# A change to a kernel

A Trainium2 kernel in raw Bass. Each change is traced through the code before it is run; then its result is given, and at the end why.

## The inputs

From the reference program:

~~~python
D_MODEL = 1024
BATCH = 1
SEQ = 256
DEPTH = 2
MOBA_HEADS = 8
HEAD_DIM = D_MODEL // MOBA_HEADS
ROT_DIM = HEAD_DIM // 4
ROPE_THETA = 500000.0
MOBA_BLOCK = 256
MOBA_TOPK = 3
MOBA_Q_CHUNK = 32
DSA_HEADS = 8
DSA_KV_HEADS = 2
DSA_TOPK_MAX = 256
DSA_Q_CHUNK = 128
IDX_HEADS = 8
IDX_DIM = 64
IDX_ROT_DIM = IDX_DIM // 4
D_FF = -(-8 * D_MODEL // (3 * 256)) * 256
MOBA_W = MOBA_HEADS * HEAD_DIM
DSA_QW = DSA_HEADS * HEAD_DIM
DSA_KVW = DSA_KV_HEADS * HEAD_DIM
IDX_QW = IDX_HEADS * IDX_DIM
IN_SIZES = (MOBA_W, MOBA_W, MOBA_W, DSA_QW, DSA_KVW, DSA_KVW, IDX_QW, IDX_DIM, IDX_HEADS, D_MODEL, D_MODEL)
N_IN = 3 * MOBA_W + DSA_QW + 2 * DSA_KVW + IDX_QW + IDX_DIM + IDX_HEADS + 2 * D_MODEL
N_MOD = 6
NORM_EPS = 1e-6
NEG_INF = -1e30
kernel_name = "hybrid_moba_dsa_gated_block"
_drawn_inputs = setup_inputs
def setup_inputs(seed: int = 0) -> dict:
    key = jax.random.key(seed)
    ks = jax.random.split(key, 16)
    f32 = jnp.float32
    x = jax.random.normal(ks[0], (BATCH, SEQ, D_MODEL), f32)
    c = jax.random.normal(ks[1], (BATCH, D_MODEL), f32)
    offset = jax.random.randint(ks[2], (BATCH, 1), 0, 4096, dtype=jnp.int32)
    positions = (offset + jnp.arange(SEQ, dtype=jnp.int32)[None, :]).astype(jnp.int32)
    def nrm(k, shape, fan_in):
        return jax.random.normal(k, shape, f32) * (fan_in ** -0.5)
    def gain(k):
        return 1.0 + 0.05 * jax.random.normal(k, (DEPTH, D_MODEL), f32)
    return {
        "x": x,
        "c": c,
        "positions": positions,
        "w_ada": nrm(ks[3], (DEPTH, D_MODEL, N_MOD * D_MODEL), D_MODEL),
        "b_ada": 0.01 * jax.random.normal(ks[4], (DEPTH, N_MOD * D_MODEL), f32),
        "g_pre_mix": gain(ks[5]),
        "g_post_mix": gain(ks[6]),
        "w_in": nrm(ks[7], (DEPTH, D_MODEL, N_IN), D_MODEL),
        "w_out": nrm(ks[8], (DEPTH, D_MODEL, D_MODEL), D_MODEL),
        "g_pre_ffn": gain(ks[9]),
        "g_post_ffn": gain(ks[10]),
        "w_gate": nrm(ks[11], (DEPTH, D_MODEL, D_FF), D_MODEL),
        "w_up": nrm(ks[12], (DEPTH, D_MODEL, D_FF), D_MODEL),
        "w_down": nrm(ks[13], (DEPTH, D_FF, D_MODEL), D_FF),
    }
def setup_inputs(seed=0):
    import zlib
    import numpy as np
    out = dict(_drawn_inputs(seed))
    spreads = {}
    factors = {}
    for name, (base, spread) in spreads.items():
        noise = np.random.default_rng([zlib.crc32(name.encode()), seed]).standard_normal(out[name].shape)
        drawn = base * np.exp(spread * noise) if base else spread * noise
        out[name] = __import__('jax').numpy.asarray(drawn.astype(out[name].dtype))
    for name, factor in factors.items():
        out[name] = (out[name] * factor).astype(out[name].dtype)
    return out
~~~

## The kernel

This version passes the check below. Parts that the changes do not touch are left out, as marked.

~~~python
from contextlib import ExitStack
import numpy as np
import concourse.bass as bass
from concourse import mybir
P = 128
D = 1024
SEQ = 256
DEPTH = 2
TT = SEQ // P
KT = D // P
DH = 128
HALF = DH // 4 // 2
# ... lines 13 to 17 left out
EPS = 1e-6
# ... lines 19 to 26 left out
N_CHUNK = 15
# ... lines 28 to 30 left out
N_FF = FF // 256
# ... lines 32 to 39 left out
FIRST_ORDER = (("scale", 0), ("unit", 0), ("shift", 0), ("shift", 1), ("unit", 1),
               ("scale", 1), ("shift", 2), ("shift", 3), ("unit", 2),
               ("scale", 2), ("shift", 4), ("shift", 5), ("scale", 3), ("shift", 6), ("shift", 7),
# ... lines 43 to 61 left out
def two_pi_parts():
    rest, parts = 2 * np.pi, []
    for low in (9, 21, 33, 45):
        part = np.floor(rest * 2.0 ** low) / 2.0 ** low
        parts.append(float(part))
        rest -= part
    return parts
RSQRT_BITS = float(0x5F3759DF - 2 ** 22 - 2 ** 31)
# ... lines 70 to 73 left out
    | {s: [u + RING for u in chunk_units(0, s - 1)] for s in range(4, N_CHUNK + 1)} \
    | {N_CHUNK + 1: [OUT_UNIT + RING]}
MADE = [p for l in range(DEPTH) for p in (
    (l, GT1), (l, SC2), (l, SH2), (l, GT2), (l + 1, SC1), (l + 1, SH1))][:PARTS * DEPTH - 2]
MIX_PIECES = {1: (2, 0)} | {s: (1, 1) for s in (2, 3, 4)} | {s: (1, 0) for s in (5, 6, 7)} \
    | {s: (1, 1) for s in range(8, 14)} | {14: (1, 0)}
FIRST_PIECES = MIX_PIECES | {1: (0, 0), 9: (2, 1), 13: (2, 1)}
MIX_TABLES = ((8, 12), (5, 11))
def mix_pieces(l, s):
    return (MIX_PIECES | {1: (1, 0), 2: (2, 1)} if l else FIRST_PIECES).get(s, (0, 0))
TOP_STEPS = range(5, 5 + N_TOP // 16)
def ffn_pieces(l):
    if l + 1 < DEPTH:
        return (0, 2, 3, 3, 3, 3, 3, 3, 2, 2, 0), (4, 8)
    return (1, 1, 1, 1, 1, 1, 1, 1, 0, 0, 0), (9,)
def up_splits(j):
# ... lines 90 to 96 stand in the diff
    return n + 1 if n < TT else TT + 2 * (n - TT) + half + 1
def last_norm(n):
    return max((m for m in range(n) if NORMS[m][3] == NORMS[n][3]), default=None)
ATTENDED = [(dsa, h + b) for dsa, h in HEAD_CHUNKS for b in range(1 + dsa)]
HEADS = len(ATTENDED)
def hybrid_decoder_trunk(nc, x_in, c_in, const_in, c_row, scale_first, shift_first, w_ada, b_ada, gains, w_stream, out):
    with ExitStack() as ctx:
        def sb(name, shape, dt=F32):
            return ctx.enter_context(nc.sbuf_tensor(name, shape, dt))
        def sem(name):
            return ctx.enter_context(nc.semaphore(name))
        ps = ctx.enter_context(nc.psum_tensor("ps", [P, 8, 512], F32))
        QKT, SCO, PTB, OUT = 4, 5, 6, 7
        sb("to_whole_kilobytes", [P, 96])
        minus = sb("minus", [P, P], F32R)
# ... lines 112 to 115 left out
        x = sb("x", [P, TT, D])
        t_hi = sb("t_hi", [P, KT, SEQ], F32R)
# ... lines 118 to 120 left out
        mixed = sb("mixed", [P, TT, D])
        wide_t = sb("wide_t", [P, 4, D])
        scale_t, shift_t, gate_t, acc = (wide_t[:, i, :] for i in range(4))
        tables = (gate_t, scale_t, shift_t)
        pj = sb("pj", [P, 3, TT, 512])
        hbuf = pj[:, :, :, :].rearrange("p b t n -> p b (t n)")
        junk = hbuf[:, 2, :]
# ... lines 128 to 147 left out
        cols = const[:, P:P + 3 * KT].rearrange("p (a k) -> p a k", a=3)
# ... lines 149 to 165 left out
        ssq = sb("ssq", [P, TT, 2])
        rstd = sb("rstd", [P, TT])
        rms = sb("rms", [P, TT, 2])
        base = sb("base", [P, TT])
        root = sb("root", [P, TT])
# ... lines 171 to 181 left out
        s_x = sem("x_landed")
        s_raw = [sem(f"raw_landed{i}") for i in range(RAW)]
        s_ada = [sem(f"ada_landed{i}") for i in range(ADA_RING)]
        s_bias = [sem(f"bias_landed{i}") for i in range(3)]
        s_scale_in = [sem(f"first_scale_block_landed{i}") for i in range(2)]
        s_shift_in = [sem(f"first_shift_block_landed{i}") for i in range(4)]
        s_gain = sem("gain_landed")
        s_out = sem("out_stored")
        s_zero = sem("sum_zeroed")
        s_shift = sem("shift_table")
        s_reduced = sem("modulation_reduced")
        s_ang = sem("angles")
        s_rope_t = sem("rotary_tables")
        s_pool = sem("pool_chain")
        s_rstd = sem("rstd_ready")
# ... lines 197 to 202 stand in the diff
        s_sin = sem("sines")
        s_hi = sem("hi_split")
        s_pj = sem("pj_copied")
        s_iqk = sem("index_qk_copied")
        s_qkT = sem("qkT_copied")
        s_relu = sem("logits_rectified")
        s_exp = sem("exp_done")
        s_pT = sem("probT_copied")
        s_act_hi = sem("act_hi_split")
        s_block_hi = sem("first_block_of_h_hi_split")
        s_sq = sem("squares_summed")
        s_silu = sem("silu_done")
        s_lo = sem("lo_split")
        s_roped = sem("roped")
        s_iacc = sem("index_summed")
# ... lines 218 to 226 left out
        s_dve = sem("dve_chain")
# ... lines 228 to 236 left out
        s_turn = sem("act_turned")
# ... lines 238 to 253 left out
        N_MM, N_ROPE, N_QT, N_TURN, N_SPLIT = 2 * N_CHUNK, N_CHUNK, N_CHUNK - 2, 12 + 2 * N_FF, 12 + 2 * N_FF
# ... lines 255 to 262 left out
        def turn_no(kind, i):
            return {"h1": -4, "mix": 0, "h2": 4, "m": 8}[kind] + i + 1
# ... lines 265 to 270 left out
        def block_no(l, kind):
            return 2 * l + (1 if kind == "h2" else 0)
# ... lines 273 to 276 left out
        def vhead(c, b=0):
            dsa, h = HEAD_CHUNKS[c - FIRST_HEAD]
            return ATTENDED.index((dsa, h + b))
        def last_head(c):
            return vhead(c, 1 if is_pair(c) else 0)
        used_units = [[chunk_units(l, c)[0] for c in range(N_CHUNK) if c != 1] + [OUT_UNIT + i for i in range(KT // 2 - 1)]
                      + sorted([up_unit(j) for j in range(N_FF)] + [down_unit(j) for j in range(N_FF - 1)])
                      for l in range(DEPTH)]
        N_USED = len(used_units[0])
        def y_no(l, mid, t, half=1):
            return 2 * (4 * l + (0 if mid else 2) + t) + half + 1
        def xup_no(l, mid, t, half=1):
            return 2 * (4 * l + (0 if mid else 2) + t) + half + 1
        def wait_rstd(eng, n):
            eng.wait_ge(s_rstd, n + 1)
        def wait_multiplied(eng, U):
            l, u = U // UNITS, U % UNITS
            if u in used_units[l]:
                eng.wait_ge(s_used, l * N_USED + used_units[l].index(u) + 1)
            elif u < OUT_UNIT:
                c = [chunk_units(l, c)[-1] for c in range(N_CHUNK)].index(u)
# ... lines 298 to 302 left out
            else:
                j = [up_unit(j) + 1 for j in range(N_FF)].index(u)
# ... lines 305 to 307 left out
        def _(sp):
            pieces = [0]
            def load_unit(l, u):
                U = l * UNITS + u
                if U >= DEPTH * UNITS:
# ... lines 313 to 317 left out
            def load_pieces(count):
                for _ in range(count):
# ... lines 320 to 325 left out
                    sp.dma_start(dst, w_ada[l, k * P:(k + 1) * P, part * D:(part + 1) * D]).then_inc(landed, 16)
# ... lines 327 to 331 left out
            for kind, i in FIRST_ORDER:
                if kind == "unit":
                    load_unit(0, i)
                elif kind == "mask":
                    sp.dma_start(causal, const_in[:, N_FIRST:]).then_inc(s_mask, 16)
                elif kind == "scale":
# ... lines 338 to 345 left out
            for l in range(DEPTH):
                if l:
                    for u in range(RAW, RING):
                        load_unit(l, u)
                    load_pieces(sum(mix_pieces(l, 1)))
                for s in range(2, N_CHUNK + 2):
                    for half in range(2):
                        for u in SPLITS[s][:-1] if half == 0 else SPLITS[s][-1:]:
                            load_unit(l, u)
                        load_pieces(mix_pieces(l, s)[half])
# ... lines 356 to 372 left out
        def _(pool):
            links = [0]
            def link(ins):
                ins.then_inc(s_pool, 1)
                links[0] += 1
                pool.wait_ge(s_pool, links[0])
            zeroed = [0]
            def seed(buf, l, part, landed):
# ... lines 381 to 383 left out
                pool.dma_start(buf[0:1, :], b_ada[l:l + 1, part * D:(part + 1) * D]).then_inc(landed, 16)
            def reduce(n, i):
                pool.wait_ge(s_adause, KT * (n + 1))
                for half in range(2):
                    cols = slice(512 * half, 512 * half + 512)
                    nc.gpsimd.partition_all_reduce(acc[:, cols], tables[i][:, cols], P,
                                                   bass.bass_isa.ReduceOp.add).then_inc(s_reduced, 1)
                    pool.wait_ge(s_reduced, 2 * n + half + 1)
            def finish(n, i, l, which):
                reduce(n, i)
                pool.dma_start(tables[i][:, :], gains[which, l:l + 1, :].broadcast_to([P, D])).then_inc(s_gain, 16)
# ... lines 395 to 401 left out
            nc.gpsimd.tensor_scalar(ang[:, 1, 0, :], ang[:, 0, 0, :], posf[:, 0:1], None, ALU.mult).then_inc(s_woken, 1)
            pool.wait_ge(s_woken, 2)
            pool.wait_ge(s_const, 16)
            link(nc.gpsimd.tensor_copy(posf[:, :], pos))
            th, turns, r, quarter, high, low, part = (ang[:, i] for i in range(7))
            for t in range(TT):
                ins = nc.gpsimd.tensor_scalar(th[:, t, :], inv_freq, posf[:, t:t + 1], None, ALU.mult)
            link(ins)
            link(nc.gpsimd.tensor_scalar(turns, th, 1.0 / (2 * np.pi), ROUND, ALU.mult, ALU.add))
            link(nc.gpsimd.tensor_scalar(turns, turns, -ROUND, None, ALU.add))
            link(nc.gpsimd.tensor_scalar(high, turns, ROUND * 2.0 ** 11, None, ALU.add))
            link(nc.gpsimd.tensor_scalar(high, high, -ROUND * 2.0 ** 11, None, ALU.add))
            link(nc.gpsimd.tensor_tensor(low, turns, high, ALU.subtract))
            parts = two_pi_parts()
            for which, i in ((high, 0), (low, 0), (high, 1), (low, 1), (high, 2), (low, 2), (high, 3)):
                link(nc.gpsimd.tensor_scalar(part, which, parts[i], None, ALU.mult))
                link(nc.gpsimd.tensor_tensor(r, th if which is high and i == 0 else r, part, ALU.subtract))
            link(nc.gpsimd.tensor_scalar(r, r, PI_IN, -PI_IN, ALU.min, ALU.max))
            link(nc.gpsimd.tensor_scalar(quarter, r, np.pi / 2, None, ALU.add))
            link(nc.gpsimd.tensor_scalar(turns, quarter, np.pi, -2 * np.pi, ALU.is_gt, ALU.mult))
            link(nc.gpsimd.tensor_tensor(quarter, quarter, turns, ALU.add))
# ... lines 423 to 425 left out
            for w, c_t, s_t, step in ((HALF, cos_t, sin_t, 1), (IHALF, icos_t, isin_t, HALF // IHALF)):
# ... lines 427 to 429 left out
                ins = nc.gpsimd.tensor_scalar(s_t[:, :, w:], sine[:, :, ::step], -1.0, None, ALU.mult)
# ... lines 431 to 433 left out
            for l in range(DEPTH):
# ... lines 435 to 437 left out
                seed(gate_t, l, GT1, s_bias[0])
                if l:
                    pool.wait_ge(s_h, 8 * l)
                seed(scale_t, l, SC2, s_bias[1])
# ... lines 442 to 447 left out
                more = l + 1 < DEPTH
                pool.wait_ge(s_xup, xup_no(l, True, 1))
                seed(gate_t, l, GT2, s_bias[0])
                if more:
                    pool.wait_ge(s_h, 8 * l + 4)
                    seed(scale_t, l + 1, SC1, s_bias[1])
# ... lines 454 to 461 left out
        def _(act):
            def split_hi(l, u, part=None):
                U = l * UNITS + u
                if U >= DEPTH * UNITS:
# ... lines 466 to 471 left out
                if part:
                    a = n // 2
                    nc.scalar.activation(w_hi[:, U % RING, 0:a], raw[:, U % RAW, 0:a], ACT.Copy).then_inc(part, 1)
                nc.scalar.activation(w_hi[:, U % RING, a:n], raw[:, U % RAW, a:n], ACT.Copy).then_inc(s_hi, 1)
            def copy_chunk(l, c, t):
                act.wait_ge(s_mm, l * N_MM + mm_no(c, t))
                src = ps[:, chunk_bank(l, c, t), :]
                if c < 2 and l:
                    act.wait_ge(s_turn, l * N_TURN + turn_no("h1", 3))
                if c == 0:
                    nc.scalar.activation(kiw[:, t, :], src[:, 0:SMALL], ACT.Copy)
                    nc.scalar.activation(pj[:, 1, t, 0:HALF_QI], src[:, SMALL:FIRST_COLS[0]], ACT.Copy).then_inc(s_pj, 1)
                    return
                dst = pj[:, c % 3, t, :]
                if c == 1:
                    nc.scalar.activation(dst[:, HALF_QI:2 * HALF_QI], src[:, 0:HALF_QI], ACT.Copy).then_inc(s_pj, 1)
# ... lines 488 to 494 left out
                if c == 2:
                    nc.scalar.activation(dst[:, 0:256], src[:, 0:256], ACT.Copy)
                    nc.scalar.activation(vb[:, t, :], src[:, 256:512], ACT.Copy).then_inc(s_pj, 1)
                elif not is_pair(c):
                    nc.scalar.activation(dst[:, 0:384], src[:, 0:384], ACT.Copy)
                    nc.scalar.activation(dst[:, 384:512], src[:, 384:512], ACT.Tanh, scale=0.5).then_inc(s_pj, 1)
                else:
                    d = dst.rearrange("p (h a n) -> p h a n", h=2, a=2)
                    q = src.rearrange("p (h a n) -> p h a n", h=2, a=2)
                    nc.scalar.activation(d[:, :, 0, :], q[:, :, 0, :], ACT.Copy)
                    nc.scalar.activation(d[:, :, 1, :], q[:, :, 1, :], ACT.Tanh, scale=0.5).then_inc(s_pj, 1)
            def softmax_exp(l, v):
# ... lines 507 to 512 left out
                nc.scalar.activation(prob[:, 0:P], sx[:, 0:P], ACT.Exp, bias=nmax[:, v % 2, 0:1], scale=-1.0,
                                     accum_out=rsum[:, v % 2, 0:1])
                nc.scalar.activation(prob[:, P:3 * P], sx[:, P:3 * P], ACT.Exp, bias=nmax[:, v % 2, 1:2], scale=-1.0,
                                     accum_out=rsum[:, v % 2, 1:2]).then_inc(s_exp, 1)
            def copy_probT(l, v):
# ... lines 518 to 522 left out
                nc.scalar.activation(probT, ps[:, PTB, 0:3 * P], ACT.Copy).then_inc(s_pT, 1)
            def copy_qkT(l, c):
                act.wait_ge(s_qT, l * N_QT + c - 1)
                if c == 2:
                    nc.scalar.activation(kbT[:, :], ps[:, QKT, :], ACT.Copy).then_inc(s_qkT, 1)
# ... lines 528 to 530 left out
                nc.scalar.activation(qkT[:, :], ps[:, QKT, :], ACT.Copy).then_inc(s_qkT, 1)
            def copy_index(l):
                act.wait_ge(s_iT, l * 3 + 1)
                nc.scalar.activation(kiT[:, :], ps[:, OUT, 0:SEQ], ACT.Copy).then_inc(s_iqk, 1)
                for i, bank in enumerate((QKT, PTB)):
                    act.wait_ge(s_iT, l * 3 + 2 + i)
                    nc.scalar.activation(region[:, 512 * i:512 * i + 512], ps[:, bank, :], ACT.Copy).then_inc(s_iqk, 1)
            def rectify(l, i):
                act.wait_ge(s_logit, 4 * l + i + 1)
                if i:
                    act.wait_ge(s_iacc, 4 * l + i)
                for b, bank in enumerate((SCO, OUT)):
                    ins = nc.scalar.activation(relu[:, b, :], ps[:, bank, 0:3 * P], ACT.Relu, scale=float(IDH) ** -0.5)
                ins.then_inc(s_relu, 1)
            def act_hi(l, kind, i, dst, src):
                act.wait_ge(s_turn, l * N_TURN + turn_no(kind, i))
                nc.scalar.activation(dst, src, ACT.Copy).then_inc(s_act_hi, 1)
            def h_hi(l, kind, t, halves=(0, 1)):
                for i in halves:
# ... lines 550 to 557 stand in the diff
                for i in range(2):
                    act.wait_ge(s_taken, 4 * l + (2 if kind == "h2" else 0) + i - 1)
                    nc.scalar.activation(t_lo[:, 4 * i:4 * i + 4, 0:P], ps[:, PTB + i, :].rearrange("p (k n) -> p k n", k=4),
                                         ACT.Copy).then_inc(s_act_lo, 1)
            def mix_hi(l, i):
                act_hi(l, "mix", i, mix_at(m_hi, t_hi, i), ps[:, QKT, :].rearrange("p (k n) -> p k n", k=4))
            def m_hi_split(l, j, t):
                if j > 1:
                    wait_multiplied(act, l * UNITS + down_unit(j - 2))
                act_hi(l, "m", 2 * j + t, m_hi[:, j % 2, :, t * P:(t + 1) * P],
                       ps[:, PTB + t, 0:256].rearrange("p (k n) -> p k n", k=2))
            def sum_squares(n):
                l, mid, of, t = NORMS[n]
                if l < 0:
                    act.wait_ge(s_x, 16)
                if n > 1:
                    wait_rstd(act, last_norm(n))
                if n:
                    act.wait_ge(s_sq, squares(n - 1))
                if l < 0:
                    nc.scalar.activation(ps[:, 0:2, :].rearrange("p b n -> p (b n)"), x[:, t, :], ACT.Square,
                                         scale=(2.0 * D) ** -0.5, accum_out=ssq[:, t, 0:1]).then_inc(s_sq, 1)
                    return
                for half in range(2):
                    cols = slice(512 * half, 512 * half + 512)
                    if of == "y":
                        act.wait_ge(s_y, y_no(l, mid, t, half))
# ... lines 585 to 597 stand in the diff
                if count == 0:
                    act.wait_ge(s_ones, 1)
                else:
                    act.wait_ge(s_called, count)
                nc.scalar.activation(called[:, :], ones[:, 0:1], ACT.Sqrt).then_inc(s_called, 1)
            def border(l, mid):
                to, kind = (l, "h2") if mid else (l + 1, "h1")
                own = [n for n, norm in enumerate(NORMS) if norm[:2] == (l, mid)]
                for n in own:
                    if l >= 0 and NORMS[n][2:] == ("x", 1):
                        if not mid:
                            h_hi(to, kind, 0)
                        h_rest(to, kind)
                    sum_squares(n)
                if l >= 0 and to < DEPTH:
                    h_hi(to, kind, 1)
            def first_hi(k):
# ... lines 615 to 617 left out
                nc.scalar.activation(ffn_m[:, k % 2, :], ps[:, QKT + k % 4, 0:SEQ], ACT.Identity,
                                     bias=first_shift[:, 1, k:k + 1], scale=first_scale[:, k:k + 1]).then_inc(s_first_h, 1)
                act.wait_ge(s_first_h, k + 1)
                nc.scalar.activation(t_hi[:, k, :], ffn_m[:, k % 2, :], ACT.Copy).then_inc(s_first_hi, 1)
            def copy_rows(p):
                act.wait_ge(s_rows, p + 1)
                nc.scalar.activation(scale_rows[p % 2], ps[:, QKT + 2 * p % 4, 2 * P:4 * P], ACT.Copy).then_inc(s_rows_sb, 1)
# ... lines 625 to 627 left out
            nc.scalar.activation(cs_wide, cs[:, :].rearrange("p (k o) -> p k o", o=1).broadcast_to([P, KT, 32]),
                                 ACT.Copy).then_inc(s_cs_wide, 1)
            sum_squares(0)
            wait_rstd(act, 0)
            nc.scalar.activation(hbuf[:, 0, :], x[:, 0, :], ACT.Copy, scale=rstd[:, 0:1]).then_inc(s_xn, 1)
            copy_rows(0)
            act.wait_ge(s_c_wide, 1)
            nc.scalar.activation(c_rows, ps[:, PTB:PTB + 2, :].rearrange("p b n -> p (b n)"), ACT.Silu).then_inc(s_c_rows, 1)
# ... lines 636 to 653 left out
            nc.scalar.activation(minus[:, :], ident, ACT.Copy, scale=-1.0).then_inc(s_minus, 1)
            for l in range(DEPTH):
# ... lines 656 to 740 left out
        def _(dve):
            links = [0]
            def link(ins):
                ins.then_inc(s_dve, 1)
                links[0] += 1
                dve.wait_ge(s_dve, links[0])
            def split_lo(l, u, part=None, made=None):
                U = l * UNITS + u
                if U >= DEPTH * UNITS:
# ... lines 750 to 752 left out
                if part:
                    a = n // 2
                    dve.wait_ge(part, u - RAW + 1)
                    nc.vector.tensor_tensor(w_lo[:, U % RING, 0:a], raw[:, U % RAW, 0:a],
                                            w_hi[:, U % RING, 0:a].bitcast(F32), ALU.subtract).then_inc(made, 1)
                dve.wait_ge(s_hi, U + 1)
                nc.vector.tensor_tensor(w_lo[:, U % RING, a:n], raw[:, U % RAW, a:n],
                                        w_hi[:, U % RING, a:n].bitcast(F32), ALU.subtract).then_inc(s_lo, 1)
            def split_lo_half(l, u, half):
                U = l * UNITS + u
                cols = slice(half * UNIT // 2, (half + 1) * UNIT // 2)
                dve.wait_ge(s_hi, U + 1)
                ins = nc.vector.tensor_tensor(w_lo[:, U % RING, cols], raw[:, U % RAW, cols],
                                              w_hi[:, U % RING, cols].bitcast(F32), ALU.subtract)
                if half:
                    ins.then_inc(s_lo, 1)
            pieces = [0]
            def add_pieces(many):
                for _ in range(many):
# ... lines 772 to 780 left out
                    nc.vector.scalar_tensor_tensor(out=buf[:, :], in0=src, scalar=cs[:, k:k + 1],
                                                   in1=buf[:, :], op0=ALU.mult, op1=ALU.add).then_inc(s_adause, 1)
                    pieces[0] += 1
            def first_rms():
                tiles = [(rms[:, t, 0:1], rstd[:, t:t + 1], rms[:, t, 1:2], ssq[:, t, 0:1]) for t in range(TT)]
                done = [0, 0]
                def linked(t, ins):
                    ins.then_inc(s_dve, 1)
                    links[0] += 1
                    done[t] = links[0]
                for t, (u, y, e, sq) in enumerate(tiles):
                    linked(t, nc.vector.tensor_scalar(u, sq, EPS / 2, None, ALU.add))
                for t, (u, y, e, sq) in enumerate(tiles):
                    dve.wait_ge(s_dve, done[t])
                    linked(t, nc.vector.tensor_scalar(y.bitcast(I32), u.bitcast(I32), -0.5, RSQRT_BITS, ALU.mult, ALU.add))
                for step in range(NEWTON):
                    for t, (u, y, e, sq) in enumerate(tiles):
                        dve.wait_ge(s_dve, done[t])
                        linked(t, nc.vector.scalar_tensor_tensor(out=e, in0=y, scalar=u, in1=y, op0=ALU.mult, op1=ALU.mult))
                    for t, (u, y, e, sq) in enumerate(tiles):
                        dve.wait_ge(s_dve, done[t])
                        ins = nc.vector.scalar_tensor_tensor(out=y, in0=e, scalar=1.5, in1=y, op0=ALU.subtract, op1=ALU.mult)
                        if step < NEWTON - 1:
                            linked(t, ins)
                        else:
                            ins.then_inc(s_rstd, 1)
            def first_sums(k):
# ... lines 808 to 810 left out
                nc.vector.tensor_tensor_reduce(junk, shift_at[k % 4], c_rows, 1.0, 0.0, ALU.mult, ALU.add,
                                               first_shift[:, 0, k:k + 1]).then_inc(s_first_sh, 1)
            def first_columns(k):
                dve.wait_ge(s_mod, k + 1)
                nc.vector.tensor_scalar(first_scale[:, k:k + 1], ps[:, QKT + k % 4, SEQ:SEQ + 1], cols[:, 1, k:k + 1],
                                        cols[:, 0, k:k + 1], ALU.add, ALU.mult)
                dve.wait_ge(s_first_sh, k + 1)
                nc.vector.tensor_tensor(first_shift[:, 1, k:k + 1], first_shift[:, 0, k:k + 1], cols[:, 2, k:k + 1],
                                        ALU.add).then_inc(s_first_cols, 1)
            def first_lo(k):
                dve.wait_ge(s_first_hi, k + 1)
                nc.vector.tensor_tensor(t_lo[:, k, :], ffn_m[:, k % 2, :], t_hi[:, k, :].bitcast(F32),
                                        ALU.subtract).then_inc(s_first_lo, 1)
            def make_table(n):
                table, extra = ((gate_t, 0.0), (scale_t, 1.0))[(n - 1) % 2]
                dve.wait_ge(s_gain, 16 * n)
                nc.vector.scalar_tensor_tensor(out=table[:, :], in0=acc[:, :], scalar=extra, in1=table[:, :],
                                               op0=ALU.add, op1=ALU.mult).then_inc(s_table, 1)
            def rotate(src, dst, heads, width, cos, sin, done):
                half = width // 2
                a = rope_a[:, 0:TT * heads * width].rearrange("p (t h w) -> p t h w", t=TT, h=heads)
                b = rope_b[:, 0:TT * heads * width].rearrange("p (t h w) -> p t h w", t=TT, h=heads)
                for t in range(TT):
                    cb = cos[:, t:t + 1, :].broadcast_to([P, heads, width])
                    sn = sin[:, t:t + 1, :].broadcast_to([P, heads, width])
                    nc.vector.tensor_tensor(a[:, t], src[:, t], cb, ALU.mult)
                    ins = nc.vector.tensor_tensor(b[:, t], src[:, t], sn, ALU.mult)
                link(ins)
                for t in range(TT):
# ... lines 840 to 843 left out
                    nc.vector.tensor_tensor(x1, a1[:, :, 0:half], b1[:, :, half:], ALU.add)
                    ins = nc.vector.tensor_tensor(x2, a1[:, :, half:], b1[:, :, 0:half], ALU.add)
                ins.then_inc(s_roped, 1)
                dve.wait_ge(s_roped, done)
            def rope(l, c):
# ... lines 849 to 852 left out
                if c == 0:
                    nc.vector.tensor_scalar(wis[:, :, :], kiw[:, :, IDH:], float(IH) ** -0.5, None, ALU.mult)
                    nc.vector.tensor_copy(kid[:, :, 0, :], kiw[:, :, 0:IDH])
                    link(nc.vector.tensor_copy(kid[:, :, 1, :], kiw[:, :, 0:IDH]))
# ... lines 857 to 871 left out
            def mask_scores(l, v):
# ... lines 873 to 877 left out
                for t, cols in enumerate((slice(0, P), slice(P, 3 * P))):
                    ins = nc.vector.tensor_tensor_reduce(sx[:, cols], ps[:, SCO, cols], m[:, cols], -SCALE, 3e38,
                                                         ALU.add, ALU.min, nmax[:, v % 2, t:t + 1])
                ins.then_inc(s_ttr, 1)
            def gate_head(l, c, b):
# ... lines 883 to 887 left out
                nc.vector.reciprocal(rinv[:, :], rsum[:, v % 2, :])
                link(nc.vector.tensor_scalar(gates, gates, 0.5, 0.5, ALU.mult, ALU.add))
                dve.wait_ge(s_av, l * HEADS + v + 1)
                cols = slice(h * DH, (h + 1) * DH)
                for t in range(TT):
                    dst = gtmp[:, t, :] if merge else mixed[:, t, cols]
                    ins = nc.vector.scalar_tensor_tensor(out=dst, in0=ps[:, OUT, t * P:(t + 1) * P],
                                                         scalar=rinv[:, t:t + 1], in1=gates[:, t, :],
                                                         op0=ALU.mult, op1=ALU.mult)
                if merge:
                    link(ins)
                    ins = nc.vector.tensor_tensor(mixed[:, :, cols], mixed[:, :, cols], gtmp, ALU.add)
                ins.then_inc(s_gated, 1)
                dve.wait_ge(s_gated, l * HEADS + v + 1)
            def add_index(l, i):
# ... lines 903 to 905 left out
                for b in range(2):
                    for t, cols in enumerate((slice(0, P), slice(P, 3 * P))):
                        first = i == 0 and b == 0
                        ins = nc.vector.scalar_tensor_tensor(
                            out=score[:, cols], in0=relu[:, b, cols], scalar=wis[:, t, 2 * i + b:2 * i + b + 1],
                            in1=causal[:, cols] if first else score[:, cols], op0=ALU.mult, op1=ALU.add)
                    if b == 0:
                        link(ins)
                ins.then_inc(s_iacc, 1)
                dve.wait_ge(s_iacc, 4 * l + i + 1)
            def take_top(last):
                for t, cols in enumerate((slice(0, P), slice(P, 3 * P))):
                    ins = nc.vector.max(max8[:, t, :], score[:, cols])
                link(ins)
                for t, cols in enumerate((slice(0, P), slice(P, 3 * P))):
                    ins = nc.vector.match_replace(score[:, cols], max8[:, t, :], score[:, cols], TAKEN)
                link(ins)
                if last:
                    link(nc.vector.tensor_scalar(keep[:, :], score[:, :], 0.5 * TAKEN, NEG, ALU.is_gt, ALU.mult))
                    link(nc.vector.tensor_tensor(keep[:, :], keep[:, :], causal, ALU.add))
            def act_lo(l, kind, i, dst, src, hi):
                dve.wait_ge(s_act_hi, l * N_SPLIT + turn_no(kind, i))
                nc.vector.tensor_tensor(dst, src, hi.bitcast(F32), ALU.subtract).then_inc(s_act_lo, 1)
            def h_lo(l, kind):
                t = 1
                for i in range(2):
                    at = (slice(None), slice(4 * i, 4 * i + 4), slice(t * P, (t + 1) * P))
                    act_lo(l, kind, 2 * t + i, t_lo[at], ps[:, PTB + i, :].rearrange("p (k n) -> p k n", k=4), t_hi[at])
            def mix_lo(l, i):
                act_lo(l, "mix", i, mix_at(m_lo, t_lo, i), ps[:, QKT, :].rearrange("p (k n) -> p k n", k=4),
                       mix_at(m_hi, t_hi, i))
# ... lines 937 to 954 stand in the diff
                    shift = shift_t[:, cols]
# ... lines 956 to 1018 stand in the diff
                if not mid and l + 1 == DEPTH:
                    for i in range(2):
                        cols = slice(512 * i, 512 * i + 512)
                        nc.vector.scalar_tensor_tensor(out=x[:, t, cols], in0=hbuf[:, t, cols], scalar=rstd[:, t:t + 1],
                                                       in1=x[:, t, cols], op0=ALU.mult, op1=ALU.add).then_inc(s_final, 1)
                    return
                for i in range(2):
                    cols = slice(512 * i, 512 * i + 512)
                    nc.vector.scalar_tensor_tensor(out=x[:, t, cols], in0=hbuf[:, t, cols], scalar=rstd[:, t:t + 1],
                                                   in1=x[:, t, cols], op0=ALU.mult, op1=ALU.add).then_inc(s_xup, 1)
            made = [0, 0]
            def border(l, mid):
                to, kind = (l, "h2") if mid else (l + 1, "h1")
                more = to < DEPTH
                gated(l, mid, 0)
# ... lines 1034 to 1046 stand in the diff
            link(nc.vector.memset(pick[:, :], 0.0))
            for j in range(4):
                ins = nc.vector.memset(pick[32 * j:32 * j + 1, :], 1.0)
            ins.then_inc(s_pick, 1)
            dve.wait_ge(s_ones, 1)
            dve.wait_ge(s_x, 16)
            nc.vector.tensor_tensor_reduce(junk, x[:, 1, :], x[:, 1, :], 0.5 / D, 0.0, ALU.mult, ALU.add,
                                           ssq[:, 1, 0:1]).then_inc(s_sq, 1)
            dve.wait_ge(s_sq, TT)
            first_rms()
            wait_rstd(dve, 1)
            nc.vector.tensor_scalar(hbuf[:, 1, :], x[:, 1, :], rstd[:, 1:2], None, ALU.mult).then_inc(s_xn, 1)
            dve.wait_ge(s_const, 16)
            link(nc.vector.tensor_scalar(cols[:, 1, :], cols[:, 1, :], 1.0, None, ALU.add))
            dve.wait_ge(s_c_rows, 1)
            first_sums(0)
# ... lines 1063 to 1091 left out
            for l in range(DEPTH):
                if l:
                    for u in range(RAW, RING):
                        split_lo(l, u)
                    add_pieces(sum(mix_pieces(l, 1)))
                for s in range(2, N_CHUNK):
# ... lines 1098 to 1123 left out
                    if s in MIX_TABLES[l]:
                        make_table(4 * l + MIX_TABLES[l].index(s) + 1)
# ... lines 1126 to 1142 left out
                for j in range(N_FF):
# ... lines 1144 to 1150 left out
                    for t in range(TT):
# ... lines 1152 to 1157 left out
                        if j:
                            dve.wait_ge(s_turn, l * N_TURN + turn_no("m", 2 * (j - 1) + t))
                        nc.vector.tensor_tensor(ffn_m[:, t, :], ffn_s[:, t, :], ps[:, QKT + t, 256:512],
                                                ALU.mult).then_inc(s_m, 1)
# ... lines 1162 to 1173 left out
                    if j in ffn_pieces(l)[1]:
                        make_table(4 * l + 3 + ffn_pieces(l)[1].index(j))
                border(l, False)
        @block.tensor
        def _(pe):
# ... lines 1179 to 1182 left out
            def hi_then_lo(l, kind, t, dst, cols, unit, between=None):
                for part in ("hi", "lo"):
                    for k in range(KT):
                        U, a = l * UNITS + unit(k), (k % 4) * cols
                        if part == "hi":
                            if t == 0:
                                if k % 4 == 0:
                                    pe.wait_ge(s_lo, U + 1)
                                if k == 0:
                                    pe.wait_ge(s_block_hi, block_no(l, kind))
                                elif k < 3:
                                    pe.wait_ge(s_minus, 1)
                                    pe.wait_ge(s_act_hi, l * N_SPLIT + turn_no(kind, k - 1))
                                    nc.tensor.matmul(ps[:, PTB + k - 1, :], minus[:, :], t_hi[:, 4 * k - 4:4 * k, 0:P],
                                                     start=False, stop=True, skip_group_check=True).then_inc(s_taken, 1)
                            elif k % 4 == 0:
                                pe.wait_ge(s_act_hi, l * N_SPLIT + turn_no(kind, 2 * t + k // 4))
                        elif k % 4 == 0:
                            pe.wait_ge(s_act_lo, l * N_SPLIT + turn_no(kind, 2 * t + k // 4))
                        w_h, w_l = w_hi[:, U % RING, a:a + cols], w_lo[:, U % RING, a:a + cols]
                        if part == "hi":
                            nc.tensor.matmul(dst, t_hi[:, k, t * P:(t + 1) * P], w_h, start=k == 0, stop=False)
                            nc.tensor.matmul(dst, t_hi[:, k, t * P:(t + 1) * P], w_l, start=False, stop=False)
# ... lines 1206 to 1214 left out
            def project(l, c, t, between=None):
# ... lines 1216 to 1228 left out
                for k in range(KT):
# ... lines 1230 to 1233 left out
                    ins = product(ps[:, bank, 0:cols], t_hi[:, k, t * P:(t + 1) * P], t_lo[:, k, t * P:(t + 1) * P],
# ... lines 1235 to 1242 left out
            def down(l, u, t, hi, lo, first, last, between=None, lo_split=0):
                U = l * UNITS + u
                pe.wait_ge(s_lo, U + 1)
                for n in range(2):
                    if lo_split and n == 0:
                        dst = ps[:, 2 * t, :]
                        for k in range(2):
                            for w in (w_hi, w_lo):
                                nc.tensor.matmul(dst, hi[:, 2 * k + t, :], w[:, U % RING, k * D:k * D + 512],
                                                 start=False, stop=False)
                        pe.wait_ge(s_act_lo, lo_split)
                        for k in range(2):
                            ins = nc.tensor.matmul(dst, lo[:, 2 * k + t, :], w_hi[:, U % RING, k * D:k * D + 512],
# ... lines 1256 to 1258 left out
                    for k in range(2):
                        a = k * D + n * 512
# ... lines 1261 to 1273 left out
            def turn_h(l, kind, t, halves=(0, 1)):
                for i in halves:
                    pe.wait_ge(s_h, 8 * l - (4 if kind == "h1" else 0) + 2 * t + i + 1)
                    if t:
                        pe.wait_ge(s_act_lo, l * N_SPLIT + turn_no(kind, i))
                    for k in range(4):
                        ins = nc.tensor.matmul(ps[:, PTB + i, k * P:(k + 1) * P], hbuf[:, t, (4 * i + k) * P:(4 * i + k + 1) * P],
                                               ident, start=k == 0, stop=k == 3, is_transpose=True)
                    ins.then_inc(s_turn, 1)
            def turn_index(l):
                pe.wait_ge(s_roped, l * N_ROPE + 2)
                turn(ps[:, OUT, :], [kid[:, t, :, :].rearrange("p a n -> p (a n)") for t in range(TT)], s_iT)
                for i, bank in enumerate((QKT, PTB)):
# ... lines 1287 to 1297 left out
            def index_logits(l, i):
# ... lines 1299 to 1303 left out
                for b, bank in enumerate((SCO, OUT)):
                    rows = slice(IDH * b, IDH * (b + 1))
# ... lines 1306 to 1422 left out
            def third_chunk(t, half):
# ... lines 1424 to 1426 left out
                for i in range(KT // 2):
                    k = KT // 2 * half + i
                    if i == 0:
                        pe.wait_ge(s_lo_part, half + 1)
# ... lines 1431 to 1439 left out
            def turn_mixed(l, i):
# ... lines 1441 to 1443 left out
                if i:
                    pe.wait_ge(s_act_lo, l * N_SPLIT + turn_no("mix", i - 1))
# ... lines 1446 to 1473 left out
            def turn_m(l, j, t):
                pe.wait_ge(s_m, 2 * (l * N_FF + j) + t + 1)
                pe.wait_ge(s_act_lo, l * N_SPLIT + (turn_no("m", 2 * (j - 1) + t) if j else turn_no("h2", 2 + t)))
                turn(ps[:, PTB + t, :], [ffn_m[:, t, k * P:(k + 1) * P] for k in range(2)], s_turn)
            def down_chunk(l, j, t):
                pe.wait_ge(s_act_lo, l * N_SPLIT + turn_no("m", 2 * j + t))
# ... lines 1480 to 1626 left out
~~~

## The check

Each version is built for the chip and then run in the instruction-level simulator with its race detector on. The run must end, and the outputs must be finite and agree with the reference within bounds. A version can fail by a data race, a semaphore race, a deadlock, NaN or inf, wrong values, a read of memory that it has not written, or a refusal by the build. The simulator fills memory that was never written with NaN and refuses most reads of bytes that still belong to an earlier tile. The race detector takes semaphore waits and drains, with what follows from them, as order. Queue order serves between TensorE's matmuls and transposes, except in the row-tile case below; on another engine it does not order a compute instruction's write after an earlier compute instruction's read, whatever the distance. It also counts as data races, when nothing orders them, two engines on one PSUM bank and 32-partition quadrant, reads included; two matmuls from different row tiles of one tiling mode into one bank and quadrant; and two Pool instructions in which different Q7 cores both read or both write the same 16 partitions, the cores being counted from each operand's start partition. A wait on an engine's compute instruction covers its earlier compute instructions. Most reads of SBUF or PSUM bytes last written under another tensor's name are refused, padding included.

## Change 1, to the kernel above

~~~diff
--- before.py
+++ after.py
@@ -90,7 +90,7 @@
     ahead = [OUT_UNIT + i + RING for i in (1, 2, 3)] if j == 0 else [down_unit(j - 2) + RING] if j > 1 else []
     return ahead, [up_unit(j) + RING, up_unit(j) + 1 + RING]
 FIRST_FILL = (4, 5, 8)
-FFN_FILL = 5
+FFN_FILL = 2
 NORMS = [(-1, False, "x", t) for t in range(TT)] + [n for l in range(DEPTH) for n in (
     (l, mid, of, t) for mid in (True, False) for t in range(TT) for of in ("yx" if mid or l + 1 < DEPTH else "y"))]
 def squares(n, half=1):
@@ -197,6 +197,7 @@
         s_base = sem("first_half_squares_and_eps")
         s_root = sem("root_taken")
         s_called = sem("root_table_called")
+        s_sum = sem("squares_and_eps_added")
         s_minus = sem("minus_identity_made")
         s_taken = sem("high_parts_taken_off")
         s_cs = sem("silu_c")
@@ -550,8 +551,11 @@
                     a = 0
                     if t == 0 and i == 0:
                         a = 1
-                        act.wait_ge(s_turn, l * N_TURN + turn_no(kind, 0))
-                        nc.scalar.activation(t_hi[:, 0, 0:P], ps[:, PTB, 0:P], ACT.Copy).then_inc(s_block_hi, 1)
+                        if kind == "h2":
+                            act.wait_ge(s_block_hi, block_no(l, kind))
+                        else:
+                            act.wait_ge(s_turn, l * N_TURN + turn_no(kind, 0))
+                            nc.scalar.activation(t_hi[:, 0, 0:P], ps[:, PTB, 0:P], ACT.Copy).then_inc(s_block_hi, 1)
                     act_hi(l, kind, 2 * t + i, t_hi[:, 4 * i + a:4 * i + 4, t * P:(t + 1) * P],
                            ps[:, PTB + i, a * P:4 * P].rearrange("p (k n) -> p k n", k=4 - a))
             def h_rest(l, kind):
@@ -585,13 +589,16 @@
                     else:
                         act.wait_ge(s_xup, xup_no(l, mid, t, half))
                     nc.scalar.activation(junk[:, cols], ps[:, 2 * t + half, :] if of == "y" else x[:, t, cols], ACT.Square,
-                                         scale=float(D) ** -0.5, accum_out=ssq[:, t, half:half + 1]).then_inc(s_sq, 1)
+                                         scale=2.0 * float(D) ** -0.5, accum_out=ssq[:, t, half:half + 1]).then_inc(s_sq, 1)
                 turned = mid and of == "y" and t == 1
                 if turned:
                     h_hi(l, "h2", 0, (0,))
                 act.wait_ge(s_sq, squares(n))
                 act.wait_ge(s_base, n - TT + 1)
                 nc.scalar.activation(root[:, t:t + 1], ssq[:, t, 1:2], ACT.Sqrt, bias=base[:, t:t + 1]).then_inc(s_root, 1)
+                if not turned:
+                    nc.scalar.activation(rms[:, t, 0:1], ssq[:, t, 1:2], ACT.Identity,
+                                         bias=base[:, t:t + 1]).then_inc(s_sum, 1)
                 if turned:
                     h_hi(l, "h2", 0, (1,))
             def call_root(count):
@@ -937,18 +944,16 @@
             def m_lo_split(l, j, t):
                 at = (slice(None), j % 2, slice(None), slice(t * P, (t + 1) * P))
                 act_lo(l, "m", 2 * j + t, m_lo[at], ps[:, PTB + t, 0:256].rearrange("p (k n) -> p k n", k=2), m_hi[at])
-            def scaled(l, mid, t):
+            def normed(l, mid, t):
+                n = NORMS.index((l, mid, "x", t))
                 dve.wait_ge(s_xup, xup_no(l, mid, t))
-                for half in range(2):
-                    cols = slice(512 * half, 512 * half + 512)
-                    nc.vector.tensor_tensor(hbuf[:, t, cols], x[:, t, cols], scale_t[:, cols], ALU.mult).then_inc(s_dve, 1)
-                    links[0] += 1
-                    if half == 0:
-                        first_half(NORMS.index((l, mid, "x", t)))
-                made[t] = links[0]
-            def normed(l, mid, t):
-                inverse_root(NORMS.index((l, mid, "x", t)))
-                wait_rstd(dve, NORMS.index((l, mid, "x", t)))
+                scale_part(t, 0, 384)
+                first_half(n)
+                scale_part(t, 384, 832)
+                inverse_root(n, (lambda: scale_part(t, 832, 928), lambda: scale_part(t, 928, D)))
+                if t == 0 and not mid:
+                    first_half(NORMS.index((l, mid, "y", 1)))
+                wait_rstd(dve, n)
                 dve.wait_ge(s_dve, made[t])
                 for i in range(2):
                     cols = slice(512 * i, 512 * i + 512)
@@ -956,63 +961,61 @@
                     nc.vector.scalar_tensor_tensor(out=hbuf[:, t, cols], in0=hbuf[:, t, cols],
                                                    scalar=rstd[:, t:t + 1], in1=shift,
                                                    op0=ALU.mult, op1=ALU.add).then_inc(s_h, 1)
-                if t == 0:
+                if t == 0 and mid:
                     first_half(NORMS.index((l, mid, "y", 1)))
             def first_half(n):
                 t = NORMS[n][3]
                 dve.wait_ge(s_sq, squares(n, 0))
-                nc.vector.tensor_scalar(base[:, t:t + 1], ssq[:, t, 0:1], EPS, None, ALU.add).then_inc(s_base, 1)
-            def negated_squares(n):
+                nc.vector.tensor_scalar(base[:, t:t + 1], ssq[:, t, 0:1], 4.0 * EPS, None, ALU.add).then_inc(s_base, 1)
+            def sum_no(n):
+                return sum(1 for m in range(TT, n + 1) if NORMS[m][1:] != (True, "y", 1))
+            def inverse_root(n, parts):
                 t = NORMS[n][3]
-                dve.wait_ge(s_sq, squares(n))
-                dve.wait_ge(s_base, n - TT + 1)
-                nc.vector.tensor_scalar(rms[:, t, 0:1], ssq[:, t, 1:2], base[:, t:t + 1], -0.5, ALU.add,
+                w, e, y = rms[:, t, 0:1], rms[:, t, 1:2], rstd[:, t:t + 1]
+                dve.wait_ge(s_root, n - TT + 1)
+                nc.vector.reciprocal(y, root[:, t:t + 1]).then_inc(s_dve, 1)
+                links[0] += 1
+                taken = links[0]
+                parts[0]()
+                dve.wait_ge(s_sum, sum_no(n))
+                dve.wait_ge(s_dve, taken)
+                nc.vector.scalar_tensor_tensor(out=e, in0=y, scalar=w, in1=y, op0=ALU.mult, op1=ALU.mult).then_inc(s_dve, 1)
+                links[0] += 1
+                squared = links[0]
+                parts[1]()
+                dve.wait_ge(s_dve, squared)
+                nc.vector.scalar_tensor_tensor(out=y, in0=e, scalar=3.0, in1=y, op0=ALU.subtract, op1=ALU.mult,
+                                               reverse0=True).then_inc(s_rstd, 1)
+            def gate_part(l, t, a, b):
+                nc.vector.tensor_tensor(hbuf[:, t, a:b], ps[:, 2 * t + a // 512, a % 512:a % 512 + b - a], gate_t[:, a:b],
                                         ALU.mult).then_inc(s_dve, 1)
                 links[0] += 1
-            def inverse_root(n):
-                t = NORMS[n][3]
-                negated_squares(n)
-                dve.wait_ge(s_root, n - TT + 1)
-                nc.vector.reciprocal(rstd[:, t:t + 1], root[:, t:t + 1]).then_inc(s_dve, 1)
-                links[0] += 1
-                dve.wait_ge(s_dve, links[0])
-                corrected(t)
-            def corrected(t):
-                u, e, y = rms[:, t, 0:1], rms[:, t, 1:2], rstd[:, t:t + 1]
-                link(nc.vector.scalar_tensor_tensor(out=e, in0=y, scalar=u, in1=y, op0=ALU.mult, op1=ALU.mult))
-                nc.vector.scalar_tensor_tensor(out=y, in0=e, scalar=1.5, in1=y, op0=ALU.add, op1=ALU.mult).then_inc(s_rstd, 1)
-            def gate_half(l, t, half):
-                cols = slice(512 * half, 512 * half + 512)
-                nc.vector.tensor_tensor(hbuf[:, t, cols], ps[:, 2 * t + half, :], gate_t[:, cols],
-                                        ALU.mult).then_inc(s_dve, 1)
+                made[t] = links[0]
+            def scale_part(t, a, b):
+                nc.vector.tensor_tensor(hbuf[:, t, a:b], x[:, t, a:b], scale_t[:, a:b], ALU.mult).then_inc(s_dve, 1)
                 links[0] += 1
                 made[t] = links[0]
             def gated(l, mid, t):
                 n = NORMS.index((l, mid, "y", t))
                 if t == 0 or l + 1 == DEPTH and not mid:
                     first_half(n)
-                y = rstd[:, t:t + 1]
-                early = t == 1 and not mid and l + 1 < DEPTH
-                if early:
-                    negated_squares(n)
                 dve.wait_ge(s_sq, squares(n, 0))
-                gate_half(l, t, 0)
-                if early:
-                    dve.wait_ge(s_root, n - TT + 1)
-                    nc.vector.reciprocal(y, root[:, t:t + 1]).then_inc(s_dve, 1)
+                gate_part(l, t, 0, 512)
+                if mid and t:
+                    dve.wait_ge(s_turn, l * N_TURN + turn_no("h2", 0))
+                    nc.vector.tensor_copy(t_hi[:, 0, 0:P], ps[:, PTB, 0:P]).then_inc(s_block_hi, 1)
+                if t == 1 and not mid and l + 1 < DEPTH:
+                    inverse_root(n, (lambda: second_half(l, t, 512, D), lambda: None))
+                    return
+                dve.wait_ge(s_sq, squares(n, 1))
+                if mid and t:
+                    nc.vector.tensor_scalar(rms[:, t, 0:1], ssq[:, t, 1:2], base[:, t:t + 1], None, ALU.add).then_inc(s_dve, 1)
                     links[0] += 1
-                    summed = links[0]
-                else:
-                    negated_squares(n)
-                dve.wait_ge(s_sq, squares(n, 1))
-                gate_half(l, t, 1)
-                if not early:
-                    dve.wait_ge(s_root, n - TT + 1)
-                    nc.vector.reciprocal(y, root[:, t:t + 1]).then_inc(s_dve, 1)
-                    links[0] += 1
-                    summed = links[0]
-                dve.wait_ge(s_dve, summed)
-                corrected(t)
+                gate_part(l, t, 512, 768)
+                inverse_root(n, (lambda: gate_part(l, t, 768, 896), lambda: gate_part(l, t, 896, D)))
+            def second_half(l, t, a, b):
+                dve.wait_ge(s_sq, squares(NORMS.index((l, False, "y", t)), 1))
+                gate_part(l, t, a, b)
             def added(l, mid, t):
                 wait_rstd(dve, NORMS.index((l, mid, "y", t)))
                 dve.wait_ge(s_dve, made[t])
@@ -1034,13 +1037,11 @@
                 added(l, mid, 0)
                 if more:
                     dve.wait_ge(s_table, 4 * l + (2 if mid else 4))
-                    scaled(l, mid, 0)
                     dve.wait_ge(s_shift, 2 * l + (1 if mid else 2))
                     normed(l, mid, 0)
                 gated(l, mid, 1)
                 added(l, mid, 1)
                 if more:
-                    scaled(l, mid, 1)
                     normed(l, mid, 1)
                     h_lo(to, kind)
             nc.vector.memset(ones[:, :], 1.0).then_inc(s_ones, 1)
~~~

### Trace

**Step 1. The hunks.**
1. `FFN_FILL` 5 to 2. Its uses are left out.
2. New semaphore `s_sum`.
3. `h_hi`, kind "h2": ScalarE waits on `s_block_hi` instead of copying `ps[:, PTB, 0:P]` (bank 6).
4. `sum_squares`: Square scale doubled; a new Identity writes `rms[:, t, 0:1]` and increments `s_sum` unless `turned`.
5. VectorE: `scaled`, `negated_squares`, `corrected`, `gate_half` replaced by `scale_part`, `gate_part`, `second_half`, a new `inverse_root`; `first_half` moved for t = 0, not mid; new `tensor_copy` into `t_hi[:, 0, 0:P]`; `reverse0=True`. Touches `hbuf`, `rms`, `rstd`, `base`, banks 0 to 3 and 6, `s_dve`, `s_base`, `s_sum`, `s_rstd`.
6. `border`: both `scaled` calls removed.

**Step 2. Numbering.** `NORMS`: 0, 1 first norms; layer 0 mid 2 (y,0), 3 (x,0), 4 (y,1), 5 (x,1); layer 0 end 6 to 9 alike; layer 1 mid 10 to 13; last 14 (y,0), 15 (y,1). `squares(n, half)` = 2 + 2(n−2) + half + 1. `turned` holds for n = 4 and 12.

**Step 3. Arithmetic.** With s = mean square + EPS: the doubled scale and `4.0 * EPS` give w = 4s, root = 2√s, y = 1/(2√s), e = y·w·y ≈ 1. The passing step is r(1.5 − 0.5·s·r²) with r = 2y, which equals y(3 − 4s·y²) = (3 − e)·y. That matches if `reverse0` makes op0 3 − e; the Trainium skill does not say. The n < 2 norms keep their own path.

**Step 4. Counts.** `s_sum` increments at n = 2, 3, 5, ... and `sum_no` gives 1, 2, 2 (n = 4), 3 (n = 5), 11 (n = 12 gives 9: eleven norms less 4 and 12), 12 at n = 15. Correcting that list: `sum_no(12)` = 9, `sum_no(14)` = 11, `sum_no(15)` = 12; ScalarE posts 14 − 2 = 12. They agree. `first_half` still runs in order 2, 3, 4, 5, ...; at the end border the order is 6, 7, 8 (inside `normed`), 9, so `s_base` = n − 1 identifies norm n. Column pieces 0–384–832–928–1024 and 0–512–768–896–1024 cover D; `gate_part(…, 512, D)` gives bank 2t+1, columns 0:512.

**Step 5. Does ScalarE's write of `rms[:, t, 0:1]` overtake VectorE's last read of w?** That read is the `e` instruction of `last_norm(n)`. `wait_rstd(act, last_norm(n))` waits on the instruction after it, which covers it. The read side has `dve.wait_ge(s_sum, sum_no(n))`. For turned n VectorE writes w itself after `s_sq` at `squares(n, 1)`; `s_dve` at `taken` is later than that link, so w has landed. Its `base[:, 1]` operand lost the wait on `s_base`. For n = 4, `first_half(4)` stands at the end of `normed(0, True, 0)`, before `gate_part(l, 1, 0, 512)` and the copy. The wait on `s_turn` orders nothing from VectorE later than `s_h`. The wait `s_sq` ≥ `squares(4, 1)` comes from ScalarE Squares, issued before `act.wait_ge(s_base, 3)`. So no printed wait directly covers it; an indirect route remains: none through `s_root`, which is awaited only later, inside `inverse_root`.

**Step 6. Following that read.** VectorE order for n = 4: two `s_h` instructions, `first_half(4)` writes `base[:, 1]` (inc `s_base` to 3), wait `s_sq`, gate part, wait `s_turn`, copy, wait `s_sq` ≥ `squares(4, 1)` = 8, then
`nc.vector.tensor_scalar(rms[:, t, 0:1], ssq[:, t, 1:2], base[:, t:t + 1], None, ALU.add)`.
The removed `negated_squares` carried `dve.wait_ge(s_base, n - TT + 1)` for this operand. `s_sq` = 8 follows `wait_rstd(act, last_norm(4))` (norm 1), `s_y`, and ScalarE's earlier waits, the latest VectorE one being `s_base` ≥ 2 for norm 3. `s_turn` at `turn_no("h2", 0)` follows `s_h` ≥ 8l+1, issued before `first_half(4)`. No semaphore orders the write before the read. Two VectorE instructions lie between them; the Trainium skill, page "VectorE: DVE Perf Modes", states that one intervening DVE instruction removed the stale same-engine read on trn2. The check denies queue order for a write after a read at any distance; this is a read after a write at distance three, and whether the detector accepts it is open. A possible race.

**Step 7. Bank 6.** The copy waits for `s_turn` at `turn_no("h2", 0)`, posted by the last of four transposes into bank 6. ScalarE reads bank 6 in `act_hi` after `act.wait_ge(s_block_hi, block_no(l, kind))`. Which value does the copy post? Increments run: h2 layer 0 (1), h1 layer 1 (2), h2 layer 1 (3); `block_no` gives 1, 2, 3. The wait is for this copy, so the engines are apart. TensorE's `minus` matmul into bank 6 follows `s_block_hi` and `s_act_hi`. No deadlock: VectorE needs `s_sq` 7, posted before ScalarE's wait, and the copy needs only `s_turn`. The previous readers of `t_hi` are TensorE matmuls before that transpose. `s_block_hi` now has two incrementing engines; 2 follows 1 through `s_sq`/`s_turn` chains of a whole FFN. The declaration of `F32R` output on VectorE has a neighbour in `t_lo` and `w_lo`, whose dtypes are left out.

**Step 8. Moved `first_half(8)`.** It writes `base[:, 1]`; last readers are ScalarE's Sqrt and Identity of n = 5, awaited by VectorE at `s_sum` ≥ 3. It waits `s_sq` ≥ `squares(8, 0)` = 15. ScalarE's `border` runs `h_hi(to, kind, 0)` only before n = 9, so norm 8's Squares need `s_y`, `rstd` of norm 5 and `s_sq` 14. None depends on `s_h`. No cycle. `ssq[:, 1, 0:1]` is next written at n = 9, after `wait_rstd(act, 8)`.

**Step 9. Does the new Identity's read of `ssq` and `base` get overtaken?** `ssq[:, t, 1:2]` is rewritten after `wait_rstd`, and that `rstd` follows `s_sum`. `base[:, 0]` for n = 3 is written after `added` waited `rstd` 2. Both close.

**Step 10. Banks 0 to 3 and `hbuf`.** Bank 2t is read by VectorE after `squares(n, 0)`, bank 2t+1 after `squares(n, 1)`, including `second_half`. `scale_part` overwrites `hbuf[:, t]` after `dve.wait_ge(s_xup, xup_no(l, mid, t))`, which covers both reads in `added`. `made[t]` is the last part, awaited in `added` and `normed`. The merged order puts `s_shift` before the scaling; its increment is left out. `y` is rewritten by `reciprocal` after `s_root`: for n = 3 ScalarE waited `s_xup` on both readers; for n = 6 the `s_h` readers are covered through TensorE and `s_y`. `root[:, t]` is guarded by `wait_rstd`.

**Step 11. Weighing.** Counts, arithmetic and PSUM accesses close. The riskiest new access is the VectorE copy from bank 6, closed by `act.wait_ge(s_block_hi, block_no(l, kind))`. One access stays unclosed by any semaphore: the read of `base[:, 1:2]` at n = 4, and again at n = 12, whose `s_base` wait left with `negated_squares`. The detector's stated order is waits and drains, with queue order granted to TensorE only, and this pair occurs on every schedule at the first mid border. The forecast is a data race there; a pass follows if distance on the queue is accepted for a read after a write.

Verdict before the run: it fails with a data race (chance of passing: 50 in 100).

### Result

The version failed with a data race.

~~~text
RaceCondition: Single-core race (core 0)
READ(base) without proper synchronization with prior op WRITE(base) which is DVE instruction #464, but this READ is only synchronized with DVE instructions through #462.
Prior Instruction I-2963 : DVE TensorScalarPtr wait:S[squares_summed]>=7 out=[dt.float32@base_set+1:[[2, 128], [1, 1]]] in=[dt.float32@ssq_set+2:[[4, 128], [1, 1]], 0.000004] op0=AluOpType.add reverse0=False op1=AluOpType.bypass reverse1=False apply_transpose=False is_tensor_scalar_addr=False is_scalar_tensor_tensor=False is_tensor_tensor_scan=False negate_second_output=False  update:S[first_half_squares_and_eps]++1
Current Instruction I-2969 : DVE TensorScalarPtr wait:S[squares_summed]>=8 out=[dt.float32@rms_set+2:[[4, 128], [1, 1]]] in=[dt.float32@ssq_set+3:[[4, 128], [1, 1]], dt.float32@base_set+1:[[2, 128], [1, 1]]] op0=AluOpType.add reverse0=False op1=AluOpType.bypass reverse1=False apply_transpose=False is_tensor_scalar_addr=False is_scalar_tensor_tensor=False is_tensor_tensor_scan=False negate_second_output=False  update:S[dve_chain]++1
~~~

## Trying a fix

Steps 5 and 6 found this fault. DVE #464, I-2963, is `first_half(4)` writing `base` column 1; I-2969 is the `rms` sum after `squares_summed` >= 8. The removed `negated_squares` held the wait on `s_base`, which the repair below restores.

~~~diff
--- before.py
+++ after.py
@@ -1010,4 +1010,5 @@
                 dve.wait_ge(s_sq, squares(n, 1))
                 if mid and t:
+                    dve.wait_ge(s_base, n - TT + 1)
                     nc.vector.tensor_scalar(rms[:, t, 0:1], ssq[:, t, 1:2], base[:, t:t + 1], None, ALU.add).then_inc(s_dve, 1)
                     links[0] += 1
~~~

The wait asks for 3 at norm 4 and 11 at norm 12, the counts that `first_half` of those norms posts earlier on the same queue, so the write of `base` has landed and no deadlock can arise. No other printed VectorE instruction reads `base`. What remains is a fault the first one hid: the effect of `FFN_FILL = 2`, the copy into `t_hi` against left-out readers, or `reverse0`. A pass is more likely than not. Chance of passing: 80 in 100.

The patched version passed the check.

The pass confirms that the restored wait cures the fault for the check; the patched version was not run on a chip. It adds order only on VectorE's own queue, up to the write of `base`, and gives up no part of the change. No other printed VectorE read of `base` needs mending. The run does not test `FFN_FILL = 2` or any other hunk alone.

## Why change 1 failed

The message fits the rule: a read on VectorE needs waits or an explicit drain that reach the write, on the same engine too. In the passing kernel the helper's own wait on `s_base` protected this operand. On trn2 the Trainium skill, "VectorE: DVE Perf Modes", reports that one intervening VectorE instruction removed a stale scalar read, and two stand here. That measurement had a `tensor_reduce` writer.

On a chip. Only the checker objects to this; by the code and the pages no harm to the result on a chip follows (not run).

The trace in hindsight. Steps 5 and 6 decided it. The result settles step 6's doubt: the detector refuses this read after a write with two instructions between. The patched version settles `reverse0=True` (step 3) and the VectorE write into `t_hi` (step 7) for the check.

Step 7 is incomplete in "The previous readers of `t_hi` are TensorE matmuls": `first_lo` reads `t_hi[:, k, :]` on VectorE as well, and `mix_lo` reads `mix_at(m_hi, t_hi, i)` there, whose definition is left out. The patched version shows no race there. Step 4's stray "11" was corrected in place to 9, 11, 12, which recount.

Steps 1 (`FFN_FILL`), 7 (dtypes, `s_block_hi` order), 8 (TensorE's order of `s_y` and `turn_h`) and 10 (`s_shift`, the route through `s_y`) rested on left-out lines. The runs showed no second fault.

To carry over. When a helper is removed and its instruction is written again inline, list the helper's waits and match each to an operand of the new instruction. In this check, an operand written earlier on VectorE needs a wait or an explicit drain that reaches its writer, even with other instructions between. The wait may be on the writer's own increment, on the increment of a later VectorE compute instruction, or on another engine's increment that follows from one of these.
